# A change to a kernel

A Trainium2 kernel in raw Bass. Each change is traced through the code before it is run; then its result is given, and at the end why.

## The inputs

From the reference program:

~~~python
D_MODEL = 1024
BATCH = 1
SEQ = 512
DEPTH = 1
CONV_WIDTH = D_MODEL
CONV_TAPS = 3
POOL_WIDTH = D_MODEL
POOL_WINDOWS = (2, 4, 8, 16)
N_POOL_GROUPS = len(POOL_WINDOWS)
POOL_GROUP = POOL_WIDTH // N_POOL_GROUPS
N_BRANCHES = 2
IN_COLS = 3 * CONV_WIDTH + POOL_WIDTH + N_BRANCHES * D_MODEL
PEER_HEADS = 8
N_KEYS = 128
N_EXPERTS = N_KEYS * N_KEYS
PEER_TOPK = 16
QUERY_DIM = 256
HALF_QUERY = QUERY_DIM // 2
TOKEN_CHUNK = 128
EPS = 1e-6
kernel_name = "hybrid_shortconv_pool_peer_block"
_drawn_inputs = setup_inputs
def setup_inputs(seed: int = 0) -> dict:
    key = jax.random.key(seed)
    ks = jax.random.split(key, 18)
    f32 = jnp.float32
    L, D = DEPTH, D_MODEL
    nrm = lambda k, shape, sc: (jax.random.normal(k, shape, f32) * sc)
    return {
        "x": jax.random.normal(ks[0], (BATCH, SEQ, D), f32),
        "norm_mix_g": 1.0 + nrm(ks[1], (L, D), 0.02),
        "w_in": nrm(ks[2], (L, D, IN_COLS), D ** -0.5),
        "conv_w": nrm(ks[3], (L, CONV_TAPS, CONV_WIDTH), CONV_TAPS ** -0.5),
        "w_conv_out": nrm(ks[4], (L, CONV_WIDTH, D), CONV_WIDTH ** -0.5),
        "pool_w": nrm(ks[5], (L, N_POOL_GROUPS, POOL_GROUP, POOL_GROUP), POOL_GROUP ** -0.5),
        "pool_scale": 1.0 + nrm(ks[6], (L, POOL_WIDTH), 0.02),
        "w_pool_out": nrm(ks[7], (L, POOL_WIDTH, D), POOL_WIDTH ** -0.5),
        "w_out": nrm(ks[8], (L, D, D), D ** -0.5),
        "norm_ffn_g": 1.0 + nrm(ks[9], (L, D), 0.02),
        "w_query": nrm(ks[10], (L, D, PEER_HEADS * QUERY_DIM), D ** -0.5),
        "sub_keys": nrm(ks[11], (L, PEER_HEADS, 2, N_KEYS, HALF_QUERY), HALF_QUERY ** -0.5),
        "expert_u": nrm(ks[12], (L, N_EXPERTS, D), D ** -0.5),
        "expert_v": nrm(ks[13], (L, N_EXPERTS, D), 0.5),
        "norm_final_g": 1.0 + nrm(ks[14], (D,), 0.02),
    }
def setup_inputs(seed=0):
    import zlib
    import numpy as np
    out = dict(_drawn_inputs(seed))
    spreads = {}
    factors = {}
    for name, (base, spread) in spreads.items():
        noise = np.random.default_rng([zlib.crc32(name.encode()), seed]).standard_normal(out[name].shape)
        drawn = base * np.exp(spread * noise) if base else spread * noise
        out[name] = __import__('jax').numpy.asarray(drawn.astype(out[name].dtype))
    for name, factor in factors.items():
        out[name] = (out[name] * factor).astype(out[name].dtype)
    return out
~~~

## The kernel

This version passes the check below. Parts that the changes do not touch are left out, as marked.

~~~python
from contextlib import ExitStack
import numpy as np
import concourse.bass as bass
import concourse.mybir as mybir
F32, F32R, U32 = mybir.dt.float32, mybir.dt.float32r, mybir.dt.uint32
ALU, ACT, AX = mybir.AluOpType, mybir.ActivationFunctionType, mybir.AxisListType
P = 128
T = 512
D = 1024
NB = D // P
TAPS = 3
WINDOWS = (2, 4, 8, 16)
PAD = max(WINDOWS)
HEADS = 8
TOPK = 16
KEYS = 128
HALVES = 2 * HEADS
CHUNKS = T // P
UNITS = CHUNKS * HEADS
EPS = 1e-6
SLOTS = 4
LOWEST = -3.4028234663852886e38
N_IN, N_POOL = 4 * NB, len(WINDOWS)
AT_POOL = N_IN
AT_GATE = AT_POOL + N_POOL
AT_OUT = AT_GATE + 4 * NB
AT_QUERY = AT_OUT + NB
# ... lines 28 to 43 stand in the diff
USES_U = USES_QUERY + HALVES // SLOTS
USES_V = USES_U + U_STEPS
# ... lines 46 to 48 left out
def ds(i, n=1):
    return bass.ds(i, n)
class MemoryMap:
    def __init__(self, nc, at):
        self.nc, self.at = nc, at
    def __call__(self, name, shape, dtype=F32):
        size = 4 * int(np.prod(shape[1:]))
        tensor = self.nc.alloc_sbuf_tensor_at(name, shape, dtype, offset=self.at)
        self.at += (size + 31) // 32 * 32
        return tensor
class Chain:
    def __init__(self, engine, sem):
        self.engine, self.sem, self.count, self.base = engine, sem, 0, 0
    def enter(self, i, per_pass):
        self.start, self.per_pass, self.count = self.base + self.count, per_pass, 0
        self.base = i * per_pass + self.start
    def leave(self, passes):
        assert self.count == self.per_pass, (self.count, self.per_pass)
        self.base, self.count = self.start + passes * self.per_pass, 0
    def did(self, instruction):
        instruction.then_inc(self.sem, 1)
        self.count += 1
    def wait(self):
        self.engine.wait_ge(self.sem, self.base + self.count)
# ... lines 73 to 79 stand in the diff
        fixed = MemoryMap(nc, (nc.sbuf_base + 31) // 32 * 32)
        h_t = fixed("h_t", [P, NB, T])
# ... lines 82 to 84 left out
        xn_hi = fixed("xn_hi", [P, NB, T], F32R)
        xn_lo = fixed("xn_lo", [P, NB, T], F32R)
        scratch = fixed("scratch", [P, 2, T])
# ... lines 88 to 93 stand in the diff
        front = MemoryMap(nc, fixed.at)
        u_hi = front("u_hi", [P, NB, T], F32R)
        u_lo = front("u_lo", [P, NB, T], F32R)
        mix_hi = front("mix_hi", [P, NB, T], F32R)
        mix_lo = front("mix_lo", [P, NB, T], F32R)
        in_loop = MemoryMap(nc, front.at)
        c_sb = in_loop("c_sb", [P, T])
        z_pad = in_loop("z_pad", [P, TAPS - 1 + T])
        conv = in_loop("conv", [P, 2, T])
        u_f = in_loop("u_f", [P, T])
        p_pad = in_loop("p_pad", [P, PAD + T])
        sums = in_loop("sums", [P, 2, PAD + T])
        pool_f = in_loop("pool_f", [P, T])
# ... lines 107 to 109 left out
        merged_hi = gate_loop("merged_hi", [P, NB, T], F32R)
        merged_lo = gate_loop("merged_lo", [P, NB, T], F32R)
        sig_a = gate_loop("sig_a", [P, T])
        sig_b = gate_loop("sig_b", [P, T])
        peer = MemoryMap(nc, fixed.at)
        keys_t = peer("keys_t", [P, HALVES, KEYS])
# ... lines 116 to 129 stand in the diff
        cand = rest("cand", [P, 2, TOPK * TOPK])
        cand_less = rest("cand_less", [P, 2, TOPK * TOPK])
        keyed = rest("keyed", [P, 4, KEYS])
        top_c = rest("top_c", [P, 2, TOPK])
        pos = rest("pos", [P, 2, TOPK], U32)
        rank = rest("rank", [P, 2, 2, TOPK], U32)
        found = rest("found", [P, 2, 2, TOPK, TOPK])
        assert rest.at <= nc.sbuf_usable_end and gate_loop.at <= nc.sbuf_usable_end
        g_build = MemoryMap(nc, fixed.at)
        oh1 = g_build("oh1", [P, SLOTS, TOKENS_PER_GROUP, KEYS])
        oh2 = g_build("oh2", [P, SLOTS, TOKENS_PER_GROUP, KEYS])
# ... lines 141 to 151 stand in the diff
        def sem(name):
            return ctx.enter_context(nc.semaphore(name))
# ... lines 154 to 159 left out
        job_done = sem("job_done")
        bank_free = [sem(f"bank_free{b}") for b in range(SLOTS)]
# ... lines 162 to 167 left out
        xn_l = sem("xn_l")
        c_copied, p_copied = sem("c_copied"), sem("p_copied")
        uf_ready, uh_ready, ul_ready = sem("uf_ready"), sem("uh_ready"), sem("ul_ready")
        pf_ready, ph_ready, pl_ready = sem("pf_ready"), sem("ph_ready"), sem("pl_ready")
        mf_ready, mh_ready, ml_ready = sem("mf_ready"), sem("mh_ready"), sem("ml_ready")
        sigmoids = sem("sigmoids")
        gf_ready, gh_ready, gl_ready = sem("gf_ready"), sem("gh_ready"), sem("gl_ready")
        q_ready, scored, scores_ready = sem("q_ready"), sem("scored"), sem("scores_ready")
        act_ready = sem("act_ready")
        act_stored = [sem(f"act_stored{b}") for b in range(SLOTS)]
        shifted, exp_ready, gates_ready = sem("shifted"), sem("exp_ready"), sem("gates_ready")
        turned, turned_copied = sem("turned"), sem("turned_copied")
        onehots_ready, onehots_used = sem("onehots_ready"), sem("onehots_used")
        g_copied = sem("g_copied")
        g_stored = [sem(f"g_stored{k}") for k in range(2)]
        act_loaded = [sem(f"act_loaded{b}") for b in range(SLOTS)]
        g_loaded = sem("g_loaded")
# ... lines 185 to 190 stand in the diff
        block = ctx.enter_context(nc.Block())
        @block.sync
        def _(sp):
            def load_raw(source, k, n, slot):
                if not isinstance(n, int) or n >= SLOTS:
                    sp.wait_ge(lo_done, n - SLOTS + 1)
                sp.dma_start(w_raw[:, slot, :], source[ds(k), :, :].rearrange("o p d -> (o p) d")
                             ).then_inc(raw_loaded[slot], 16)
# ... lines 199 to 240 left out
        def _(pool):
            pool.memset(ones[:], 1.0).then_inc(consts, 1)
            pool.memset(z_pad[:, 0:TAPS - 1], 0.0).then_inc(consts, 1)
            pool.memset(p_pad[:, 0:PAD], 0.0).then_inc(consts, 1)
            pool.memset(ident[:], 0.0).then_inc(consts, 1)
            pool.iota(iota_rank[:], pattern=[[1, TOPK]], base=0, channel_multiplier=0).then_inc(consts, 1)
            pool.iota(iota_key[:], pattern=[[1, KEYS]], base=0, channel_multiplier=0,
                      allow_small_or_imprecise_dtypes=True).then_inc(consts, 1)
# ... lines 249 to 269 stand in the diff
                act.wait_ge(var_ready, count)
                act.activation(scratch[:, 0, :], row_stat[:], ACT.Sqrt).then_inc(root_ready, 1)
            def split_weight(n, slot, times):
                act.wait_ge(raw_loaded[slot], 16 * times)
                if not isinstance(n, int) or n >= SLOTS:
                    act.wait_ge(job_done, n - SLOTS + 1)
                act.activation(w_hi[:, slot, :], w_raw[:, slot, :], ACT.Copy).then_inc(hi_done, 1)
# ... lines 277 to 289 left out
            norm_hi(0)
            split_weight(2, 2, 1)
# ... lines 292 to 308 stand in the diff
                    j = 2 * g + jo
# ... lines 310 to 314 left out
                    act.activation(mix_hi[:, j, :], mixed_f[:], ACT.Copy).then_inc(mh_ready, 1)
# ... lines 316 to 332 left out
            with act.Fori(0, HALVES // SLOTS) as i:
                def copy_scores(b):
                    act.wait_ge(scored, SLOTS * i + (b + 1))
                    act.activation(scores[:, :, ds(SLOTS * i + b), :].rearrange("p c o n -> p c (o n)"),
                                   bank[4 + b][:].rearrange("p (c n) -> p c n", c=CHUNKS),
                                   ACT.Copy).then_inc(scores_ready, 1)
                for b in range(SLOTS):
                    act.wait_ge(job_done, SLOTS * i + (AT_QUERY + b + 1))
                    act.activation(q_sb[:, b, :], bank[b][:], ACT.Copy).then_inc(q_ready, 1)
                    split_weight(SLOTS * i + (AT_QUERY + SLOTS + b), b, i + (AT_QUERY // SLOTS + 2))
# ... lines 343 to 353 stand in the diff
                    act.wait_ge(g_stored[q // 8], 16 * s)
                act.wait_ge(onehots_used, GROUPS_PER_STEP * s + (SLOTS + q + 1))
                t = TOKENS_PER_GROUP * (q % 8)
                act.activation(g_sb[:, q // 8, :, t:t + TOKENS_PER_GROUP].rearrange("p e t -> p t e"),
                               bank[4 + q % SLOTS][:].rearrange("p (t e) -> p t e", e=KEYS),
                               ACT.Copy).then_inc(g_copied, 1)
# ... lines 360 to 369 left out
            act.wait_ge(shifted, 1)
            act.activation(best[:], best[:], ACT.Exp).then_inc(exp_ready, 1)
            for b in range(SLOTS):
# ... lines 373 to 379 stand in the diff
                g_step(s)
            with act.Fori(PLAIN_AT, U_STEPS - 1) as step:
                for b in range(SLOTS):
                    gelu_tile(step, b)
            def split_a(m, b):
                act.wait_ge(af_ready, m + 1)
                act.activation(a_hi[:, b, :], a_f[:, b % 2, :], ACT.Copy).then_inc(ah_ready, 1)
# ... lines 387 to 392 stand in the diff
                    split_a(SLOTS * g + b, b)
# ... lines 394 to 399 left out
        @block.tensor
# ... lines 401 to 424 stand in the diff
                if g >= 2:
                    pe.wait_ge(mf_ready, 2 * (g - 1))
                for jo in range(2):
                    to = bank[4 + 2 * (g % 2) + jo]
                    for ki in range(2):
                        hi, lo = k_block(w_hi, g, 2 * ki + jo), k_block(w_lo, g, 2 * ki + jo)
# ... lines 431 to 433 left out
                        last = pe.matmul(to[:], lo, x_hi, start=False, stop=ki == 1)
                last.then_inc(job_done, 1)
            with pe.Fori(0, NB) as i:
                for b, (a_h, a_l) in enumerate(((xn_hi, xn_lo), (xn_hi, xn_lo), (u_hi, u_lo), (mix_hi, mix_lo))):
                    if b == 2:
# ... lines 439 to 451 stand in the diff
                    pe.wait_ge(q_ready, SLOTS * i + (b + 1))
                    for c in range(CHUNKS):
                        last = pe.matmul(bank[4 + b][:, c * KEYS:(c + 1) * KEYS], q_sb[:, b, c * P:(c + 1) * P],
                                         keys_t[:, ds(SLOTS * i + b), :].rearrange("p o n -> p (o n)"),
# ... lines 456 to 477 stand in the diff
                for b in range(SLOTS):
                    u_tile(s + ONEHOT_AT, b)
                    for q in range(4 * b, 4 * b + 4):
                        pe.wait_ge(onehots_ready, GROUPS_PER_STEP * s + (q + 1))
                        pe.wait_ge(g_copied, GROUPS_PER_STEP * s + (q + 1))
                        for t in range(TOKENS_PER_GROUP):
                            last = pe.matmul(bank[4 + q % SLOTS][:, t * KEYS:(t + 1) * KEYS],
                                             oh1[:, q % SLOTS, t, :], oh2[:, q % SLOTS, t, :],
                                             start=True, stop=True)
                        last.then_inc(onehots_used, 1)
# ... lines 488 to 490 left out
            def v_tile(g, b, first=False, final=False):
                pe.wait_ge(lo_done, SLOTS * g + (AT_V + b + 1))
                pe.wait_ge(al_ready, SLOTS * g + (b + 1))
                for j in range(NB):
# ... lines 495 to 508 stand in the diff
                for b in range(SLOTS):
# ... lines 510 to 515 stand in the diff
                          ).then_inc(summed, 1)
        @block.vector
        def _(dve):
            chain = Chain(dve, dve_step)
            norms = [0]
            def split_weight(n, slot):
                dve.wait_ge(hi_done, n + 1)
                dve.tensor_tensor(w_lo[:, slot, :], w_raw[:, slot, :], w_hi[:, slot, :].bitcast(F32),
                                  ALU.subtract).then_inc(lo_done, 1)
# ... lines 525 to 553 left out
            for b in range(SLOTS):
                dve.sem_inc(bank_free[b], 1)
# ... lines 556 to 559 left out
            norm_apply(0, COL_G_MIX)
# ... lines 561 to 593 stand in the diff
                    chain.did(dve.tensor_tensor(sums[:, side, begin:], source[:, begin:],
                                                source[:, begin - width:PAD + T - width], ALU.add))
                    chain.wait()
# ... lines 597 to 599 left out
                chain.did(dve.scalar_tensor_tensor(pool_f[:], source[:, PAD:], 1.0 / window, p_pad[:, PAD:],
                                                   ALU.mult, ALU.subtract))
# ... lines 602 to 611 stand in the diff
                    in_block(i, window)
# ... lines 613 to 638 left out
            with dve.Fori(0, NB // SLOTS) as i:
                chain.enter(i, SLOTS)
                for b in range(SLOTS):
# ... lines 642 to 646 left out
                    dve.sem_inc(bank_free[b], 1)
                    chain.wait()
                    chain.did(dve.tensor_tensor(row_stat[:], row_stat[:], scratch[:, b % 2, :], ALU.add))
            chain.leave(NB // SLOTS)
            chain.wait()
            dve.sem_inc(h_ready, 1)
# ... lines 653 to 686 stand in the diff
                                            top_v[:, :, 1, :].unsqueeze(2).broadcast_to(shape), ALU.add))
# ... lines 688 to 700 left out
                chain.hold(held)
# ... lines 702 to 745 stand in the diff
                    for q in range(4 * b, 4 * b + 4):
                        dve.wait_ge(onehots_used, GROUPS_PER_STEP * s + (q + 1))
                        for t in range(TOKENS_PER_GROUP):
# ... lines 749 to 751 left out
                            last = dve.tensor_scalar(oh2[:, q % SLOTS, t, :], iota_key[:], e2_t[:, token],
# ... lines 753 to 761 stand in the diff
                    dve.wait_ge(g_loaded, 16 * g + 16)
# ... lines 763 to 767 left out
                dve.tensor_tensor(a_f[:, b % 2, :].rearrange("p (c t) -> p c t", t=PIECE),
                                  act_in[:, b, :].rearrange("p (c t) -> p c t", t=PIECE),
                                  g_in[:, :, b, :], ALU.mult).then_inc(af_ready, 1)
# ... lines 771 to 774 left out
            for b in range(SLOTS):
# ... lines 776 to 786 stand in the diff
            dve.wait_ge(summed, 2 * NB + 1)
            inverse_rms(bank[0][:])
            for j in range(NB):
                dve.scalar_tensor_tensor(out_sb[:, j, :], h_t[:, j, :],
                                         params[:, COL_G_FIN + j:COL_G_FIN + j + 1], row_stat[:],
                                         ALU.mult, ALU.mult).then_inc(out_ready, 1)
# ... lines 793 to 796 left out
def kernel(x, norm_mix_g, w_in, conv_w, w_conv_out, pool_w, pool_scale, w_pool_out, w_out, norm_ffn_g,
# ... lines 798 to 801 left out
    w = tiles(a["w_in"][0]).reshape(6, NB, P, D)
    by_block = lambda *parts: np.stack(parts, 1).reshape(-1, P, D)
# ... lines 804 to 806 left out
    arrays = {
        "x_t": a["x"][0].T.reshape(NB, P, T).transpose(1, 0, 2),
# ... lines 809 to 815 stand in the diff
        "query": tiles(a["w_query"][0]),
# ... lines 817 to 828 stand in the diff
    return np.ascontiguousarray(got.transpose(1, 0, 2).reshape(D, T).T).reshape(1, T, D)
~~~

## The check

Each version is built for the chip and then run in the instruction-level simulator with its race detector on. The run must end, and the outputs must be finite and agree with the reference within bounds. A version can fail by a data race, a semaphore race, a deadlock, NaN or inf, wrong values, a read of memory that it has not written, or a refusal by the build. The simulator fills memory that was never written with NaN and refuses most reads of bytes that still belong to an earlier tile. The race detector takes semaphore waits and drains, with what follows from them, as order. Queue order serves between TensorE's matmuls and transposes, except in the row-tile case below; on another engine it does not order a compute instruction's write after an earlier compute instruction's read, whatever the distance. It also counts as data races, when nothing orders them, two engines on one PSUM bank and 32-partition quadrant, reads included; two matmuls from different row tiles of one tiling mode into one bank and quadrant; and two Pool instructions in which different Q7 cores both read or both write the same 16 partitions, the cores being counted from each operand's start partition. A wait on an engine's compute instruction covers its earlier compute instructions. Most reads of SBUF or PSUM bytes last written under another tensor's name are refused, padding included.

## Change 1, to the kernel above

~~~diff
--- before.py
+++ after.py
@@ -28,16 +28,23 @@
 AT_U = AT_QUERY + HALVES
 AT_V = AT_U + KEYS
 N_TILES = AT_V + KEYS
-TOPK_STEPS = UNITS // 2
+GT = P
+DT = T - GT
+DENSE = slice(GT, T)
+PAIRS = HEADS * TOPK
+ROW_SLOTS = 4
+TOPK_STEPS = UNITS // 2 - 3
 ONEHOT_AT = TOPK_STEPS + 2
 TOKENS_PER_STEP = 64
-ONEHOT_STEPS = T // TOKENS_PER_STEP
+ONEHOT_STEPS = DT // TOKENS_PER_STEP
 PLAIN_AT = ONEHOT_AT + ONEHOT_STEPS
 U_STEPS = KEYS // SLOTS
 TOKENS_PER_GROUP = 4
 GROUPS_PER_STEP = TOKENS_PER_STEP // TOKENS_PER_GROUP
+ROWS_ONEHOT = 2 * 8
+ROWS_PLAIN = ROWS_ONEHOT + ONEHOT_STEPS * 4
 PIECE = 32
-N_PIECES = T // PIECE
+N_PIECES = DT // PIECE
 USES_GATE = NB
 USES_OUT = USES_GATE + NB
 USES_QUERY = USES_OUT + NB // SLOTS
@@ -73,7 +80,7 @@
     def hold(self, carrier):
         self.wait()
         self.engine.sem_inc(carrier, 1)
-def build(nc, x_t, params_d, w_in_d, pool_d, gate_d, w_out_d, query_d, keys_d, u_d, v_d, out_d,
+def build(nc, x_t, params_d, w_in_d, pool_d, gate_d, w_out_d, query_d, keys_d, u_d, v_d, u_rows, out_d,
           act_dram, g_dram):
     ctx = ExitStack()
     with ctx:
@@ -88,6 +95,7 @@
         row_stat = fixed("row_stat", [P, T])
         ones = fixed("ones", [P, P])
         ident = fixed("ident", [P, P])
+        ident_r = fixed("ident_r", [P, P], F32R)
         iota_key = fixed("iota_key", [P, KEYS])
         iota_rank = fixed("iota_rank", [P, TOPK], U32)
         params = fixed("params", [P, N_PARAMS])
@@ -116,14 +124,21 @@
         q_sb = peer("q_sb", [P, SLOTS, T])
         scores = peer("scores", [P, CHUNKS, HALVES, KEYS])
         rest = MemoryMap(nc, peer.at)
-        act_out = rest("act_out", [P, SLOTS, T])
-        e1_t = rest("e1_t", [P, T])
-        e2_t = rest("e2_t", [P, T])
-        gate_t = rest("gate_t", [P, T])
-        best = rest("best", [P, UNITS, TOPK])
-        e1 = rest("e1", [P, UNITS, TOPK])
-        e2 = rest("e2", [P, UNITS, TOPK])
-        denom = rest("denom", [P, UNITS])
+        act_out = rest("act_out", [P, SLOTS, DT])
+        e1_t = rest("e1_t", [P, DT])
+        e2_t = rest("e2_t", [P, DT])
+        gate_t = rest("gate_t", [P, DT])
+        best = rest("best", [P, CHUNKS, HEADS, TOPK])
+        e1 = rest("e1", [P, CHUNKS, HEADS, TOPK])
+        e2 = rest("e2", [P, CHUNKS, HEADS, TOPK])
+        denom = rest("denom", [P, CHUNKS, HEADS])
+        expert = rest("expert", [P, 2 * PAIRS + ROW_SLOTS], U32)
+        row_index = rest("row_index", [P, ROW_SLOTS], U32)
+        rows = rest("rows", [P, ROW_SLOTS, D])
+        x_tok = rest("x_tok", [P, D])
+        after_topk = MemoryMap(nc, rest.at)
+        out_tok = after_topk("out_tok", [P, D])
+        dots = after_topk("dots", [P, PAIRS])
         top_v = rest("top_v", [P, 2, 2, TOPK])
         top_i = rest("top_i", [P, 2, 2, TOPK], U32)
         less = rest("less", [P, 4, KEYS])
@@ -141,11 +156,11 @@
         g_sb = g_build("g_sb", [P, 2, KEYS, PIECE])
         assert g_build.at <= peer.at
         v_part = MemoryMap(nc, fixed.at)
-        act_in = v_part("act_in", [P, SLOTS, T])
+        act_in = v_part("act_in", [P, SLOTS, DT])
         g_in = v_part("g_in", [P, N_PIECES, SLOTS, PIECE])
-        a_f = v_part("a_f", [P, 2, T])
-        a_hi = v_part("a_hi", [P, SLOTS, T], F32R)
-        a_lo = v_part("a_lo", [P, SLOTS, T], F32R)
+        a_f = v_part("a_f", [P, 2, DT])
+        a_hi = v_part("a_hi", [P, SLOTS, DT], F32R)
+        a_lo = v_part("a_lo", [P, SLOTS, DT], F32R)
         assert v_part.at <= peer.at
         out_sb = MemoryMap(nc, fixed.at)("out_sb", [P, NB, T])
         bank = [ctx.enter_context(nc.psum_tensor(f"bank{b}", [P, T], F32)) for b in range(8)]
@@ -185,6 +200,13 @@
         af_ready, ah_ready, al_ready = sem("af_ready"), sem("ah_ready"), sem("al_ready")
         acc_done = sem("acc_done")
         h2_ready, out_ready, out_stored = sem("h2_ready"), sem("out_ready"), sem("out_stored")
+        ident_ready = sem("ident_ready")
+        x_turned, x_tok_ready = sem("x_turned"), sem("x_tok_ready")
+        rows_loaded = [sem(f"rows_loaded{k}") for k in range(ROW_SLOTS)]
+        wait_carried = sem("wait_carried")
+        rows_used = sem("rows_used")
+        dots_gelu = sem("dots_gelu")
+        tok_done = sem("tok_done")
         var_ready, root_ready = sem("var_ready"), sem("root_ready")
         held = sem("held")
         dve_step = sem("dve_step")
@@ -249,21 +271,35 @@
             pool.wait_ge(consts, 6)
             pool.affine_select(out=ident[:], in_=ident[:], compare_op=ALU.not_equal, fill=1.0, base=0,
                                pattern=[[-1, P]], channel_multiplier=1).then_inc(consts, 1)
-            def store_activations(step):
-                for b in range(SLOTS):
+            def gather(table, r, slot):
+                pool.wait_ge(rows_used, r + 1)
+                pool.sem_inc(wait_carried, 1)
+                pool.indirect_dma_start(out=rows[:, slot, :], out_offset=None,
+                                        in_=table.rearrange("a p d -> (a p) d"),
+                                        in_offset=bass.IndirectOffsetOnAxis(ap=row_index[:, slot:slot + 1], axis=0)
+                                        ).then_inc(rows_loaded[slot], 16)
+            def store_activations(step, gathers=0, at=0):
+                for b in range(SLOTS):
+                    for k in range(gathers * b, gathers * (b + 1)):
+                        gather(u_rows, at + k, k % ROW_SLOTS)
                     pool.wait_ge(act_ready, SLOTS * step + (b + 1))
                     pool.dma_start(act_dram[ds(SLOTS * step + b), :, :].rearrange("o p t -> (o p) t"),
                                    act_out[:, b, :]).then_inc(act_stored[b], 16)
-            with pool.Fori(0, ONEHOT_AT) as step:
+            with pool.Fori(0, TOPK_STEPS) as step:
                 store_activations(step)
+            with pool.Fori(0, 2) as s:
+                store_activations(s + TOPK_STEPS, 2, 8 * s)
             with pool.Fori(0, ONEHOT_STEPS) as s:
-                store_activations(s + ONEHOT_AT)
+                store_activations(s + ONEHOT_AT, 1, 4 * s + ROWS_ONEHOT)
                 for k in range(2):
                     pool.wait_ge(g_copied, GROUPS_PER_STEP * s + (SLOTS + GROUPS_PER_STEP // 2 * (k + 1)))
                     pool.dma_start(g_dram[:, ds(2 * s + k), :, :].rearrange("p o e t -> p (o e) t"),
                                    g_sb[:, k, :, :]).then_inc(g_stored[k], 16)
-            with pool.Fori(PLAIN_AT, U_STEPS) as step:
-                store_activations(step)
+            with pool.Fori(0, U_STEPS - PLAIN_AT) as s:
+                store_activations(s + PLAIN_AT, 2, 8 * s + ROWS_PLAIN)
+            with pool.Fori(0, PAIRS // ROW_SLOTS) as g:
+                for slot in range(ROW_SLOTS):
+                    gather(v_d, ROW_SLOTS * g + (PAIRS + slot), slot)
         @block.scalar
         def _(act):
             def root(count):
@@ -292,17 +328,17 @@
             split_weight(3, 3, 1)
             with act.Fori(0, NB) as i:
                 act.wait_ge(job_done, SLOTS * i + 1)
-                act.activation(c_sb[:], bank[0][:], ACT.Copy).then_inc(c_copied, 1)
+                act.activation(p_pad[:, PAD:], bank[0][:], ACT.Copy).then_inc(p_copied, 1)
                 split_weight(SLOTS * i + 4, 0, i + 2)
+                act.wait_ge(job_done, SLOTS * i + 2)
+                act.activation(c_sb[:], bank[1][:], ACT.Copy).then_inc(c_copied, 1)
                 split_weight(SLOTS * i + 5, 1, i + 2)
+                act.wait_ge(pf_ready, i + 1)
+                act.activation(mix_hi[:, ds(i), :], pool_f[:], ACT.Copy).then_inc(ph_ready, 1)
                 split_weight(SLOTS * i + 6, 2, i + 2)
+                split_weight(SLOTS * i + 7, 3, i + 2)
                 act.wait_ge(uf_ready, i + 1)
                 act.activation(u_hi[:, ds(i), :], u_f[:], ACT.Copy).then_inc(uh_ready, 1)
-                act.wait_ge(job_done, SLOTS * i + 4)
-                act.activation(p_pad[:, PAD:], bank[3][:], ACT.Copy).then_inc(p_copied, 1)
-                split_weight(SLOTS * i + 7, 3, i + 2)
-                act.wait_ge(pf_ready, i + 1)
-                act.activation(mix_hi[:, ds(i), :], pool_f[:], ACT.Copy).then_inc(ph_ready, 1)
             for g in range(N_POOL):
                 act.wait_ge(job_done, AT_POOL + g + 1)
                 for jo in range(2):
@@ -343,11 +379,14 @@
                     if b >= 1:
                         copy_scores(b - 1)
                 copy_scores(SLOTS - 1)
+            for k in range(2):
+                act.wait_ge(x_turned, k + 1)
+                act.activation(x_tok[:, k * T:(k + 1) * T], bank[4 + k][:], ACT.Copy).then_inc(x_tok_ready, 1)
             def gelu_tile(step, b):
                 act.wait_ge(job_done, SLOTS * step + (AT_U + b + 1))
                 if not isinstance(step, int) or step > 0:
                     act.wait_ge(act_stored[b], 16 * step)
-                act.activation(act_out[:, b, :], bank[b][:], ACT.Gelu).then_inc(act_ready, 1)
+                act.activation(act_out[:, b, :], bank[b][:, DENSE], ACT.Gelu).then_inc(act_ready, 1)
                 split_weight(SLOTS * step + (AT_U + SLOTS + b), b, step + (AT_U // SLOTS + 2))
             def copy_g(s, q):
                 if q % 8 == 0 and not isinstance(s, int):
@@ -373,7 +412,7 @@
                 gelu_tile(TOPK_STEPS + 1, b)
             for k, turned_to in enumerate((e1_t, e2_t, gate_t)):
                 act.wait_ge(turned, k + 1)
-                act.activation(turned_to[:], bank[4 + k][:], ACT.Copy).then_inc(turned_copied, 1)
+                act.activation(turned_to[:], bank[4 + k][:, 0:DT], ACT.Copy).then_inc(turned_copied, 1)
             act.sem_inc(g_copied, SLOTS)
             g_step(0)
             with act.Fori(1, ONEHOT_STEPS) as s:
@@ -387,6 +426,8 @@
             for b in range(SLOTS):
                 gelu_tile(U_STEPS - 1, b)
                 split_a(b, b)
+            act.wait_ge(rows_used, ROW_SLOTS + PAIRS)
+            act.activation(dots[:], dots[:], ACT.Gelu).then_inc(dots_gelu, 1)
             with act.Fori(1, KEYS // SLOTS) as g:
                 for b in range(SLOTS):
                     split_weight(SLOTS * g + (AT_V + b), b, g + (AT_V // SLOTS + 1))
@@ -401,24 +442,26 @@
         def _(pe):
             def k_block(tensor, slot, k):
                 return tensor[:, slot, k * P:(k + 1) * P]
-            def tile_product(n, b, uses, act_hi, act_lo):
+            def tile_product(n, b, uses, act_hi, act_lo, parts=None, base=0, tokens=slice(0, T)):
                 pe.wait_ge(lo_done, n + 1)
                 pe.wait_ge(bank_free[b], uses)
                 for k in range(NB):
+                    if parts is not None:
+                        pe.wait_ge(parts, base + k + 1)
                     hi, lo = k_block(w_hi, b, k), k_block(w_lo, b, k)
-                    pe.matmul(bank[b][:], hi, act_hi[:, k, :], start=k == 0, stop=False)
-                    pe.matmul(bank[b][:], hi, act_lo[:, k, :], start=False, stop=False)
-                    last = pe.matmul(bank[b][:], lo, act_hi[:, k, :], start=False, stop=k == NB - 1)
+                    out = bank[b][:, tokens]
+                    pe.matmul(out, hi, act_hi[:, k, tokens], start=k == 0, stop=False)
+                    pe.matmul(out, hi, act_lo[:, k, tokens], start=False, stop=False)
+                    last = pe.matmul(out, lo, act_hi[:, k, tokens], start=False, stop=k == NB - 1)
                 last.then_inc(job_done, 1)
             pe.wait_ge(consts, 7)
             for j in range(NB):
                 pe.wait_ge(squared, j + 1)
                 pe.matmul(bank[4][:], ones[:], scratch[:, j % 2, :], start=j == 0, stop=j == NB - 1
                           ).then_inc(summed, 1)
-            pe.wait_ge(xn_l, NB)
             with pe.Fori(0, NB) as i:
                 for b in range(SLOTS):
-                    tile_product(SLOTS * i + b, b, i + 1, xn_hi, xn_lo)
+                    tile_product(SLOTS * i + b, b, i + 1, xn_hi, xn_lo, xn_l if b == 0 else None)
             pe.wait_ge(pl_ready, NB)
             for g in range(N_POOL):
                 pe.wait_ge(lo_done, AT_POOL + g + 1)
@@ -439,13 +482,12 @@
                         pe.wait_ge(ul_ready, NB)
                         pe.wait_ge(ml_ready, NB)
                     tile_product(SLOTS * i + (AT_GATE + b), b, i + (USES_GATE + 1), a_h, a_l)
-            pe.wait_ge(gl_ready, NB)
             with pe.Fori(0, NB // SLOTS) as i:
                 for b in range(SLOTS):
-                    tile_product(SLOTS * i + (AT_OUT + b), b, i + (USES_OUT + 1), merged_hi, merged_lo)
+                    tile_product(SLOTS * i + (AT_OUT + b), b, i + (USES_OUT + 1), merged_hi, merged_lo,
+                                 gl_ready if b == 0 else None)
             pe.wait_ge(h_ready, NB + 1)
             pe.matmul(bank[4][:], ones[:], row_stat[:], start=True, stop=True).then_inc(summed, 1)
-            pe.wait_ge(xn_l, 2 * NB)
             pe.wait_ge(keys_loaded, 16)
             with pe.Fori(0, HALVES // SLOTS) as i:
                 def score(b):
@@ -456,22 +498,30 @@
                                          start=True, stop=True)
                     last.then_inc(scored, 1)
                 for b in range(SLOTS):
-                    tile_product(SLOTS * i + (AT_QUERY + b), b, i + (USES_QUERY + 1), xn_hi, xn_lo)
+                    tile_product(SLOTS * i + (AT_QUERY + b), b, i + (USES_QUERY + 1), xn_hi, xn_lo,
+                                 xn_l if b == 0 else None, NB)
                     if b >= 1:
                         score(b - 1)
                 score(SLOTS - 1)
+            pe.wait_ge(scores_ready, HALVES)
+            pe.wait_ge(ident_ready, 1)
+            for k in range(2):
+                for j in range(4 * k, 4 * k + 4):
+                    at = bank[4 + k][:, (j - 4 * k) * P:(j - 4 * k + 1) * P]
+                    pe.matmul(at, xn_hi[:, j, 0:GT], ident_r[:], start=True, stop=False)
+                    last = pe.matmul(at, xn_lo[:, j, 0:GT], ident_r[:], start=False, stop=True)
+                last.then_inc(x_turned, 1)
             def u_tile(step, b):
-                tile_product(SLOTS * step + (AT_U + b), b, step + (USES_U + 1), xn_hi, xn_lo)
+                tile_product(SLOTS * step + (AT_U + b), b, step + (USES_U + 1), xn_hi, xn_lo, tokens=DENSE)
             with pe.Fori(0, ONEHOT_AT) as step:
                 for b in range(SLOTS):
                     u_tile(step, b)
-            pe.wait_ge(scores_ready, HALVES)
+            pe.wait_ge(x_tok_ready, 2)
             pe.wait_ge(gates_ready, 1)
             for k, tensor in enumerate((e1, e2, best)):
-                for c in range(CHUNKS):
-                    last = pe.transpose(bank[4 + k][:, c * P:(c + 1) * P],
-                                        tensor[:, c * HEADS:(c + 1) * HEADS, :].rearrange("p u r -> p (u r)"),
-                                        ident[:])
+                for c in range(1, CHUNKS):
+                    last = pe.transpose(bank[4 + k][:, (c - 1) * P:c * P],
+                                        tensor[:, c, :, :].rearrange("p h r -> p (h r)"), ident[:])
                 last.then_inc(turned, 1)
             pe.sem_inc(onehots_used, SLOTS)
             with pe.Fori(0, ONEHOT_STEPS) as s:
@@ -495,14 +545,12 @@
                     if first and j < SLOTS:
                         pe.wait_ge(bank_free[j], USES_V + 1)
                     hi, lo = k_block(w_hi, b, j), k_block(w_lo, b, j)
-                    pe.matmul(bank[j][:], hi, a_hi[:, b, :], start=first, stop=False)
-                    pe.matmul(bank[j][:], hi, a_lo[:, b, :], start=False, stop=False)
-                    last = pe.matmul(bank[j][:], lo, a_hi[:, b, :], start=False, stop=final)
-                    if final:
-                        last.then_inc(acc_done, 1)
-                if not final:
-                    last.then_inc(job_done, 1)
-            pe.wait_ge(g_copied, SLOTS + T // TOKENS_PER_GROUP)
+                    out = bank[j][:, DENSE]
+                    pe.matmul(out, hi, a_hi[:, b, :], start=first, stop=False)
+                    pe.matmul(out, hi, a_lo[:, b, :], start=False, stop=False)
+                    last = pe.matmul(out, lo, a_hi[:, b, :], start=False, stop=final)
+                last.then_inc(job_done, 1)
+            pe.wait_ge(g_copied, SLOTS + DT // TOKENS_PER_GROUP)
             for b in range(SLOTS):
                 v_tile(0, b, first=b == 0)
             with pe.Fori(1, KEYS // SLOTS - 1) as g:
@@ -510,6 +558,9 @@
                     v_tile(g, b)
             for b in range(SLOTS):
                 v_tile(KEYS // SLOTS - 1, b, final=b == SLOTS - 1)
+            pe.wait_ge(tok_done, 1)
+            for j in range(NB):
+                pe.transpose(bank[j][:, 0:GT], out_tok[:, j * P:(j + 1) * P], ident[:]).then_inc(acc_done, 1)
             for j in range(NB):
                 pe.wait_ge(squared, 2 * NB + j + 1)
                 pe.matmul(bank[0][:], ones[:], scratch[:, j % 2, :], start=j == 0, stop=j == NB - 1
@@ -561,33 +612,11 @@
             for b in range(1, SLOTS):
                 split_weight(b, b)
             dve.wait_ge(consts, 7)
+            dve.tensor_copy(ident_r[:], ident[:]).then_inc(ident_ready, 1)
             def in_block(i, window):
                 tap = lambda k: params[:, ds(TAPS * i + (COL_CONV + k))]
-                dve.wait_ge(c_copied, i + 1)
+                dve.wait_ge(p_copied, i + 1)
                 dve.sem_inc(bank_free[0], 1)
-                dve.wait_ge(job_done, SLOTS * i + 2)
-                chain.did(dve.tensor_tensor(z_pad[:, TAPS - 1:], bank[1][:], c_sb[:], ALU.mult))
-                split_weight(SLOTS * i + 4, 0)
-                chain.wait()
-                dve.sem_inc(bank_free[1], 1)
-                chain.did(dve.tensor_scalar(conv[:, 0, :], z_pad[:, 0:T], tap(0), None, ALU.mult))
-                chain.wait()
-                chain.did(dve.scalar_tensor_tensor(conv[:, 1, :], z_pad[:, 1:1 + T], tap(1), conv[:, 0, :],
-                                                   ALU.mult, ALU.add))
-                chain.wait()
-                chain.did(dve.scalar_tensor_tensor(conv[:, 0, :], z_pad[:, 2:2 + T], tap(2), conv[:, 1, :],
-                                                   ALU.mult, ALU.add))
-                split_weight(SLOTS * i + 5, 1)
-                dve.wait_ge(job_done, SLOTS * i + 3)
-                chain.wait()
-                dve.tensor_tensor(u_f[:], bank[2][:], conv[:, 0, :], ALU.mult).then_inc(uf_ready, 1)
-                split_weight(SLOTS * i + 6, 2)
-                dve.wait_ge(uh_ready, i + 1)
-                dve.sem_inc(bank_free[2], 1)
-                dve.tensor_tensor(u_lo[:, ds(i), :], u_f[:], u_hi[:, ds(i), :].bitcast(F32), ALU.subtract
-                                  ).then_inc(ul_ready, 1)
-                dve.wait_ge(p_copied, i + 1)
-                dve.sem_inc(bank_free[3], 1)
                 source, width, side = p_pad[:], 1, 0
                 while width < window:
                     begin = 2 * width - 1
@@ -602,10 +631,33 @@
                 chain.wait()
                 dve.tensor_tensor(pool_f[:, 0:window], edge[:, 0:window], p_pad[:, PAD:PAD + window],
                                   ALU.subtract).then_inc(pf_ready, 1)
-                split_weight(SLOTS * i + 7, 3)
+                split_weight(SLOTS * i + 4, 0)
                 dve.wait_ge(ph_ready, i + 1)
                 dve.tensor_tensor(mix_lo[:, ds(i), :], pool_f[:], mix_hi[:, ds(i), :].bitcast(F32),
                                   ALU.subtract).then_inc(pl_ready, 1)
+                split_weight(SLOTS * i + 5, 1)
+                dve.wait_ge(c_copied, i + 1)
+                dve.sem_inc(bank_free[1], 1)
+                dve.wait_ge(job_done, SLOTS * i + 3)
+                chain.did(dve.tensor_tensor(z_pad[:, TAPS - 1:], bank[2][:], c_sb[:], ALU.mult))
+                split_weight(SLOTS * i + 6, 2)
+                chain.wait()
+                dve.sem_inc(bank_free[2], 1)
+                chain.did(dve.tensor_scalar(conv[:, 0, :], z_pad[:, 0:T], tap(0), None, ALU.mult))
+                chain.wait()
+                chain.did(dve.scalar_tensor_tensor(conv[:, 1, :], z_pad[:, 1:1 + T], tap(1), conv[:, 0, :],
+                                                   ALU.mult, ALU.add))
+                chain.wait()
+                chain.did(dve.scalar_tensor_tensor(conv[:, 0, :], z_pad[:, 2:2 + T], tap(2), conv[:, 1, :],
+                                                   ALU.mult, ALU.add))
+                dve.wait_ge(job_done, SLOTS * i + 4)
+                chain.wait()
+                dve.tensor_tensor(u_f[:], bank[3][:], conv[:, 0, :], ALU.mult).then_inc(uf_ready, 1)
+                split_weight(SLOTS * i + 7, 3)
+                dve.wait_ge(uh_ready, i + 1)
+                dve.sem_inc(bank_free[3], 1)
+                dve.tensor_tensor(u_lo[:, ds(i), :], u_f[:], u_hi[:, ds(i), :].bitcast(F32), ALU.subtract
+                                  ).then_inc(ul_ready, 1)
             for g, window in enumerate(WINDOWS):
                 with dve.Fori(2 * g, 2 * g + 2) as i:
                     chain.enter(i - 2 * g, 4 + (window.bit_length() - 1) + 2)
@@ -653,34 +705,29 @@
             dve.wait_ge(summed, NB + 1)
             inverse_rms(bank[4][:])
             norm_apply(NB, COL_G_FFN)
-            with dve.Fori(0, HALVES // SLOTS) as i:
-                for b in range(SLOTS):
-                    dve.wait_ge(q_ready, SLOTS * i + (b + 1))
-                    dve.sem_inc(bank_free[b], 1)
-                    split_weight(SLOTS * i + (AT_QUERY + SLOTS + b), b)
             def u_split(step, b):
                 dve.wait_ge(act_ready, SLOTS * step + (b + 1))
                 dve.sem_inc(bank_free[b], 1)
                 split_weight(SLOTS * step + (AT_U + SLOTS + b), b)
-            def retrieve(i, split):
-                table = scores[:].rearrange("p c q n -> p (c q) n")
+            def retrieve(h, c, split):
                 halves = [(k, k // 2, k % 2) for k in range(4)]
                 row = lambda k: keyed[:, k, :]
-                chain.did(dve.tensor_copy(keyed[:], table[:, ds(4 * i, 4), :]))
+                chain.did(dve.tensor_copy(keyed[:].rearrange("p (u h) n -> p u h n", u=2),
+                                          scores[:, c:c + 2, ds(2 * h, 2), :]))
                 chain.hold(held)
-                for k, u, h in halves:
-                    chain.did(dve.max(top_v[:, u, h, 0:8], row(k)))
+                for k, u, half in halves:
+                    chain.did(dve.max(top_v[:, u, half, 0:8], row(k)))
                 chain.hold(held)
-                for k, u, h in halves:
-                    chain.did(dve.max_index(top_i[:, u, h, 0:8], top_v[:, u, h, 0:8], row(k)))
-                    chain.did(dve.match_replace(less[:, k, :], top_v[:, u, h, 0:8], row(k), LOWEST))
+                for k, u, half in halves:
+                    chain.did(dve.max_index(top_i[:, u, half, 0:8], top_v[:, u, half, 0:8], row(k)))
+                    chain.did(dve.match_replace(less[:, k, :], top_v[:, u, half, 0:8], row(k), LOWEST))
                 split(0)
                 chain.hold(held)
-                for k, u, h in halves:
-                    chain.did(dve.max(top_v[:, u, h, 8:16], less[:, k, :]))
+                for k, u, half in halves:
+                    chain.did(dve.max(top_v[:, u, half, 8:16], less[:, k, :]))
                 chain.hold(held)
-                for k, u, h in halves:
-                    chain.did(dve.max_index(top_i[:, u, h, 8:16], top_v[:, u, h, 8:16], less[:, k, :]))
+                for k, u, half in halves:
+                    chain.did(dve.max_index(top_i[:, u, half, 8:16], top_v[:, u, half, 8:16], less[:, k, :]))
                 shape = [P, 2, TOPK, TOPK]
                 chain.did(dve.tensor_tensor(cand[:].rearrange("p u (a b) -> p u a b", a=TOPK),
                                             top_v[:, :, 0, :].unsqueeze(3).broadcast_to(shape),
@@ -702,44 +749,79 @@
                 for u in range(2):
                     chain.did(dve.max_index(pos[:, u, 8:16], unit(u)[:, 8:16], cand_less[:, u, :]))
                 chain.wait()
-                chain.did(dve.tensor_copy(best[:, ds(2 * i, 2), :], top_c[:]))
+                chain.did(dve.tensor_copy(best[:, c:c + 2, ds(h), :], top_c[:].unsqueeze(2)))
                 chain.did(dve.tensor_single_scalar(rank[:, 0, :, :], pos[:], 4, ALU.logical_shift_right))
                 chain.did(dve.tensor_single_scalar(rank[:, 1, :, :], pos[:], TOPK - 1, ALU.bitwise_and))
                 chain.wait()
-                for h in range(2):
-                    chain.did(dve.tensor_tensor(found[:, h], rank[:, h].unsqueeze(3).broadcast_to(shape),
+                for half in range(2):
+                    chain.did(dve.tensor_tensor(found[:, half], rank[:, half].unsqueeze(3).broadcast_to(shape),
                                                 iota_rank[:].unsqueeze(1).unsqueeze(1).broadcast_to(shape),
                                                 ALU.is_equal))
                 split(3)
                 chain.wait()
-                for h in range(2):
-                    chain.did(dve.tensor_tensor(found[:, h], found[:, h],
-                                                top_i[:, :, h, :].unsqueeze(2).broadcast_to(shape), ALU.mult))
-                chain.wait()
-                for h, to in enumerate((e1, e2)):
-                    chain.did(dve.tensor_reduce(to[:, ds(2 * i, 2), :], found[:, h], AX.X, ALU.add))
+                for half in range(2):
+                    chain.did(dve.tensor_tensor(found[:, half], found[:, half],
+                                                top_i[:, :, half, :].unsqueeze(2).broadcast_to(shape), ALU.mult))
+                chain.wait()
+                for half, to in enumerate((e1, e2)):
+                    chain.did(dve.tensor_reduce(to[:, c:c + 2, ds(h), :].rearrange("p c o r -> p c (o r)"),
+                                                found[:, half], AX.X, ALU.add))
+            def q_split(i, b):
+                dve.wait_ge(q_ready, SLOTS * i + b + 1)
+                dve.sem_inc(bank_free[b], 1)
+                split_weight(AT_QUERY + SLOTS * (i + 1) + b, b)
+            for b in range(SLOTS):
+                q_split(0, b)
+            for i, (h, c) in enumerate(((0, 0), (0, 2), (1, 0)), 1):
+                dve.wait_ge(scores_ready, SLOTS)
+                retrieve(h, c, lambda b: q_split(i, b))
+                chain.wait()
+            retrieve(1, 2, lambda b: u_split(0, b))
+            chain.wait()
             dve.wait_ge(scores_ready, HALVES)
-            with dve.Fori(0, TOPK_STEPS) as i:
-                chain.enter(i, 41)
-                retrieve(i, lambda b: u_split(i, b))
-                chain.wait()
-            chain.leave(TOPK_STEPS)
-            first_best = best[:, :, 0:1]
-            chain.did(dve.tensor_copy(denom[:], first_best.rearrange("p u o -> p (u o)")))
+            with dve.Fori(2, HEADS) as h:
+                chain.enter(h - 2, 2 * 41)
+                for k in range(2):
+                    retrieve(h, 2 * k, lambda b: u_split(2 * h + (k - 3), b))
+                    chain.wait()
+            chain.leave(HEADS - 2)
+            flat = lambda tensor: tensor[:, 0, :, :].rearrange("p h r -> p (h r)")
+            for k in range(2):
+                chain.did(dve.scalar_tensor_tensor(expert[:, k * PAIRS:(k + 1) * PAIRS], flat(e2), float(KEYS),
+                                                   flat(e1), ALU.mult, ALU.add))
             chain.wait()
-            dve.tensor_tensor(best[:], best[:], denom[:].unsqueeze(2).broadcast_to([P, UNITS, TOPK]),
-                              ALU.subtract).then_inc(shifted, 1)
+            chain.did(dve.tensor_copy(expert[:, 2 * PAIRS:], expert[:, 0:ROW_SLOTS]))
+            chain.did(dve.tensor_copy(row_index[:], expert[:, 0:ROW_SLOTS]))
+            chain.wait()
+            dve.sem_inc(rows_used, ROW_SLOTS)
+            over_ranks = lambda tensor: tensor[:].unsqueeze(3).broadcast_to([P, CHUNKS, HEADS, TOPK])
+            chain.did(dve.tensor_copy(denom[:].unsqueeze(3), best[:, :, :, 0:1]))
+            chain.wait()
+            dve.tensor_tensor(best[:], best[:], over_ranks(denom), ALU.subtract).then_inc(shifted, 1)
+            def use_row(r, slot, times, use):
+                dve.wait_ge(rows_loaded[slot], 16 * times)
+                dve.tensor_copy(row_index[:, slot:slot + 1], expert[:, ds(r + ROW_SLOTS)])
+                use(r, slot).then_inc(rows_used, 1)
+            def dot(r, slot):
+                return dve.scalar_tensor_tensor(rows[:, slot, :], rows[:, slot, :], 1.0, x_tok[:], ALU.mult, ALU.mult,
+                                                accum_out=dots[:, ds(r)])
+            def u_dots(s, b, per_tile, at):
+                for k in range(per_tile * b, per_tile * (b + 1)):
+                    use_row(SLOTS * per_tile * s + (at + k), k % ROW_SLOTS,
+                            per_tile * s + (at // ROW_SLOTS + k // ROW_SLOTS + 1), dot)
+            dve.wait_ge(x_tok_ready, 2)
             for b in range(SLOTS):
                 u_split(TOPK_STEPS, b)
+                u_dots(0, b, 2, 0)
             dve.wait_ge(exp_ready, 1)
             chain.did(dve.tensor_reduce(denom[:], best[:], AX.X, ALU.add))
             chain.wait()
             chain.did(dve.reciprocal(denom[:], denom[:]))
             chain.wait()
-            dve.tensor_tensor(best[:], best[:], denom[:].unsqueeze(2).broadcast_to([P, UNITS, TOPK]),
-                              ALU.mult).then_inc(gates_ready, 1)
+            dve.tensor_tensor(best[:], best[:], over_ranks(denom), ALU.mult).then_inc(gates_ready, 1)
             for b in range(SLOTS):
                 u_split(TOPK_STEPS + 1, b)
+                u_dots(0, b, 2, 8)
             dve.wait_ge(turned_copied, 3)
             with dve.Fori(0, ONEHOT_STEPS) as s:
                 for b in range(SLOTS):
@@ -753,9 +835,11 @@
                                                      gate_t[:, token], ALU.is_equal, ALU.mult)
                         last.then_inc(onehots_ready, 1)
                     u_split(s + ONEHOT_AT, b)
-            with dve.Fori(PLAIN_AT, U_STEPS - 1) as step:
-                for b in range(SLOTS):
-                    u_split(step, b)
+                    u_dots(s, b, 1, ROWS_ONEHOT)
+            with dve.Fori(0, U_STEPS - 1 - PLAIN_AT) as s:
+                for b in range(SLOTS):
+                    u_split(s + PLAIN_AT, b)
+                    u_dots(s, b, 2, ROWS_PLAIN)
             def mask(m, g, b):
                 dve.wait_ge(act_loaded[b], 16 * g + 16)
                 if b == 0:
@@ -776,11 +860,27 @@
                 mask(b, 0, b)
                 u_split(U_STEPS - 1, b)
                 mask_lo(b, b)
+                u_dots(0, b, 2, PAIRS - 8)
+            def accumulate(r, slot):
+                return dve.scalar_tensor_tensor(out_tok[:], rows[:, slot, :], dots[:, ds(r - PAIRS)], out_tok[:],
+                                                ALU.mult, ALU.add)
+            def v_row(g, b):
+                dve.wait_ge(rows_used, ROW_SLOTS * g + (PAIRS + b))
+                use_row(ROW_SLOTS * (g - 1) + (PAIRS + b), b, g + PAIRS // ROW_SLOTS, accumulate)
+            dve.wait_ge(dots_gelu, 1)
+            chain.did(dve.tensor_tensor(dots[:], dots[:], flat(best), ALU.mult))
+            chain.did(dve.memset(out_tok[:], 0.0))
+            chain.wait()
             with dve.Fori(1, KEYS // SLOTS) as g:
                 for b in range(SLOTS):
                     mask(SLOTS * g + b, g, b)
                     split_weight(SLOTS * g + (AT_V + b), b)
                     mask_lo(SLOTS * g + b, b)
+                    v_row(g, b)
+            for b in range(SLOTS):
+                v_row(KEYS // SLOTS, b)
+            dve.wait_ge(rows_used, ROW_SLOTS + 2 * PAIRS)
+            dve.sem_inc(tok_done, 1)
             for j in range(NB):
                 dve.wait_ge(acc_done, j + 1)
                 dve.tensor_tensor(h_t[:, j, :], bank[j][:], h_t[:, j, :], ALU.add).then_inc(h2_ready, 1)
@@ -809,7 +909,7 @@
         "params": np.concatenate([per_channel(a["norm_mix_g"][0]), per_channel(a["norm_ffn_g"][0]),
                                   per_channel(a["norm_final_g"]), per_channel(a["pool_scale"][0]),
                                   conv_cols, inv_count], 1),
-        "w_in": by_block(w[1], w[2], w[0], w[3]),
+        "w_in": by_block(w[3], w[1], w[2], w[0]),
         "pool": np.concatenate([pool_tiles, np.zeros_like(pool_tiles)], 2),
         "gate": by_block(w[4], w[5], tiles(a["w_conv_out"][0]), tiles(a["w_pool_out"][0])),
         "w_out": tiles(a["w_out"][0]),
@@ -817,12 +917,13 @@
         "keys": a["sub_keys"][0].transpose(3, 0, 1, 2).reshape(P, HALVES, KEYS),
         "u": a["expert_u"][0].reshape(KEYS, KEYS, NB, P).transpose(1, 3, 2, 0).reshape(KEYS, P, D),
         "v": a["expert_v"][0].reshape(KEYS, KEYS, D).transpose(1, 0, 2),
+        "u_rows": a["expert_u"][0].reshape(KEYS, KEYS, D).transpose(1, 0, 2),
     }
     arrays = {k: np.ascontiguousarray(v) for k, v in arrays.items()}
     nc = bacc.Bacc("TRN2", target_bir_lowering=False, num_devices=1)
     aps = [nc.dram_tensor(k, v.shape, F32, kind="ExternalInput").ap() for k, v in arrays.items()]
     out = nc.dram_tensor("out", (P, NB, T), F32, kind="ExternalOutput").ap()
-    act_dram = nc.dram_tensor("act_dram", (KEYS, P, T), F32, kind="Internal").ap()
+    act_dram = nc.dram_tensor("act_dram", (KEYS, P, DT), F32, kind="Internal").ap()
     g_dram = nc.dram_tensor("g_dram", (P, N_PIECES, KEYS, PIECE), F32, kind="Internal").ap()
     build(nc, *aps, out, act_dram, g_dram)
     got = run_bass_kernel_spmd(nc, [arrays], core_ids=[0]).results[0]["out"]
~~~

### Trace

1. The diff, hunk by hunk.
- Constants: GT=128, DT=384, PAIRS=128, ROW_SLOTS=4, TOPK_STEPS=13, ONEHOT_AT=15, ONEHOT_STEPS=6, PLAIN_AT=21, ROWS_ONEHOT=16, ROWS_PLAIN=40, N_PIECES=12.
- `build` gains `u_rows`; new `ident_r` (F32R).
- `rest`: DT-wide buffers, new `expert`, `row_index`, `rows`, `x_tok`. `out_tok` and `dots` lie over `top_v` and the buffers after it.
- `v_part` narrowed to DT; new semaphores.
- Pool: `gather` by indirect DMA through `row_index` into `rows`, with `rows_used`, `wait_carried`, `rows_loaded`.
- ACT: input loop reordered (bank 0 to `p_pad`, bank 1 to `c_sb`); `x_tok` copies from banks 4 and 5; DENSE slices; Gelu on `dots`.
- PE: per-block waits `parts`; `xn` turned into banks 4 and 5; three-chunk transposes; `out_tok` transposed into `bank[j][:, 0:GT]`; `acc_done` moved there.
- DVE: `in_block` reordered; `retrieve(h, c, ...)`; `use_row`, `dot`, `accumulate`, `v_row`.
- Host: `w_in` order, `u_rows`, `act_dram` width.

2. Input loop. The new `w_in` order puts the pool block in bank 0, c in bank 1, its partner in bank 2 and the gate in bank 3, matching `bank[0]` to `p_pad`, `bank[1]` to `c_sb`, `bank[2]*c_sb`, `bank[3]*conv`.
- Does ACT overwrite `p_pad` in trip 1 under DVE's trip-0 reads? ACT trip 0 ends with `wait_ge(uf_ready, 1)`, a DVE instruction after all `p_pad` reads and after the `c_sb` read. That covers both buffers.
- `pool_f` in trip 1: the read for `mix_lo` precedes the `chain.did` on `z_pad`, which `chain.wait()` awaits. ACT's read is covered by `ph_ready`.
- `u_f` in trip 1: `u_lo` reads it at the end of trip 0, and trip 1's chain waits on later `sums` instructions.
- `lo_done` counts stay in the order 4, 5, 6, 7. For a cycle: ACT split 5 needs `job_done` 2; DVE waits `ph_ready`, which ACT gives after split 5 and `pf_ready`; `pf_ready` precedes DVE split 4. ACT split 7 needs job 4 only. Nothing waits in a ring.

3. `parts`. Trip 0, b=0 waits `xn_l >= k+1` for k=0..7, reaching 8 as the removed wait did. The query loop uses base NB and reaches 16; `gl_ready` reaches 8. Tiles b=1..3 follow on the same queue.

4. Retrieval counts. The splits are q_split 0..3 (query trips), `u_split(0)` in `retrieve(1, 2)`, then `2*h + (k-3)` for h=2..7, giving 1..12. Steps 13 and 14 follow by hand, 15..20 in the one-hot loop, 21..30 in the plain loop, and 31 last. `scores_ready >= 4` covers halves 0..3, that is heads 0 and 1. The per-pass count 41 depends on left-out lines; the changed lines keep the number of `chain.did` calls.

5. Banks 4 and 5. PE waits `scores_ready >= HALVES` before writing them. ACT reads after `x_turned`. PE's next write (the transposes) waits `x_tok_ready >= 2`. Each 128-column pair has start then stop before the next start, so the cleared written-bits belong to finished groups.

6. Row numbering. Pool: loop one gives r = 0..15, with slots k%4. One-hot gives `4*s + 16 + b` = 16..39. Plain has 11 trips, `8*s + 40 + k` = 40..127. V gives 128..255. DVE: 0..7, 8..15, 16..39, 40..119 (10 trips), `PAIRS - 8` gives 120..127, and `v_row` g=1..32 gives 128..255. `times` = r//4+1: r=0 gives 1, r=4 gives 2, r=16 gives 5, r=120 gives 31, r=128 gives 33, r=255 gives 64. `expert` index `r + 4` reaches 259 of 260 columns, all written. `rows_used` ends at 4+256=260, equal to `ROW_SLOTS + 2 * PAIRS`.

7. Can the `row_index` rewrite meet the gather that reads it? `use_row(0, 0)` waits `rows_loaded[0] >= 16`, the full completion of gather 0, then writes `row_index[:, 0:1]`. Gather 4 waits `rows_used >= 5`, incremented by `dot(0)`, which comes after the copy on DVE, and a wait on an engine's compute instruction covers its earlier compute instructions. The same wait frees `rows[:, 0]`. One DMA per slot is in flight on each `rows_loaded`. The first four gathers wait 1..4, met by `sem_inc(rows_used, 4)` after `chain.wait()`. Whether the detector carries the Pool wait to the DMA's index read through `sem_inc(wait_carried, 1)` the Trainium skill does not say; the printed wait stands before the DMA in the Pool queue.

8. Deadlock across Pool, ACT, DVE? Pool step 13, b=0: gathers 0 and 1, then the store waits `act_ready`. ACT's Gelu needs `act_stored` of step 12, issued earlier. DVE does `u_split(13, 0)` then rows 0 and 1. At b=2, gathers 4 and 5 need dots 0 and 1, done at b=0. In step 31, ACT waits `rows_used >= 132` after its four tiles; DVE's dots 120..127 need gathers that need only earlier dots and stores of step 31. The V gathers 128..131 need 129..132, then `dots_gelu` releases DVE. No cycle appears.

9. Aliased `out_tok` and `dots`. `dots` begins 4096 bytes into the retrieval scratch, and its first write follows the `chain.wait()` after the last retrieve. Every column 0..127 is written through `accum_out` before ACT's Gelu at `rows_used >= 132`. `out_tok` is set by `memset` before the first `accumulate`. No read of stale names.

10. `accumulate` chain. Row 128 (g=1, b=0) waits `rows_used >= 132`, after `chain.wait()` on the memset. Row 129 waits 133 = 4+128+1, the increment of row 128. Row 255 (g=32, b=3) waits 128+128+3=259, the count after row 254. Each read-modify-write of `out_tok` is ordered.

11. Final transposes. Is the dense sum in columns 128..511 disturbed? The transposes follow the last V matmul on the PE queue; per the Trainium skill, "PSUM — Partial Sum Buffer", a first-matmul flag clears bits and leaves data. They wait `tok_done`. DVE reads `bank[j]` after `acc_done >= j+1`, with PE then on bank j+1. All 512 columns are written. The final tile's extra `job_done` increment is waited on by no printed line.

12. Values. `u_rows[a, p]` = expert `p*128 + a`, flat index `a*128 + p`. The index is `e2*128 + e1`, so the row is expert `e1*128 + e2`, and `v` has the same layout. The fp32 result up to 16383 is exact. `flat(best)` holds the gates at column h*16+rank, as `dots` does.

13. Space. `rest` grows by `rows` 16384, `x_tok` 4096, `expert` 1056, `row_index` 32, `ident_r` 512, and shrinks by 2048+1536: net 18496 bytes. Visible total: fixed 55296 plus constants about 2100, peer 49152, rest head 38624, scratch about 13600, near 160 KiB. The weight slots (about 48 KiB if three of [P, 4, D]) are declared in left-out lines: 49152 more gives about 207900 against roughly 212992. Lines 82 to 84 and the size of `params` are not printed, so the byte sum cannot be closed.

14. Weighing. No certain fault follows from the printed lines. Remaining doubts are the tight space, the indirect DMA's operand rules, and the ordering of the index read. The riskiest new access is the gather's read of `row_index` against the unsignalled `tensor_copy`, closed by `use(r, slot).then_inc(rows_used, 1)` with `pool.wait_ge(rows_used, r + 1)`. The forecast is a pass.

Verdict before the run: it passes the check (chance of passing: 60 in 100).

### Result

The version passed the check.

## Why change 1 passed

A near version failed with a data race:

~~~text
RaceCondition: Single-core race (core 0)
WRITE(product_95) without proper synchronization with prior op WRITE(product_95) which is DVE instruction #1015, but this WRITE is only synchronized with DVE instructions through #1011.
[cut]
~~~

From that version to this one:

~~~diff
--- before.py
+++ after.py
@@ -138,5 +138,4 @@
         x_tok = rest("x_tok", [P, D])
         after_topk = MemoryMap(nc, rest.at)
-        product = after_topk("product", [P, D])
         out_tok = after_topk("out_tok", [P, D])
         dots = after_topk("dots", [P, PAIRS])
@@ -205,4 +204,5 @@
         x_turned, x_tok_ready = sem("x_turned"), sem("x_tok_ready")
         rows_loaded = [sem(f"rows_loaded{k}") for k in range(ROW_SLOTS)]
+        wait_carried = sem("wait_carried")
         rows_used = sem("rows_used")
         dots_gelu = sem("dots_gelu")
@@ -274,4 +274,5 @@
             def gather(table, r, slot):
                 pool.wait_ge(rows_used, r + 1)
+                pool.sem_inc(wait_carried, 1)
                 pool.indirect_dma_start(out=rows[:, slot, :], out_offset=None,
                                         in_=table.rearrange("a p d -> (a p) d"),
@@ -803,5 +804,5 @@
                 use(r, slot).then_inc(rows_used, 1)
             def dot(r, slot):
-                return dve.scalar_tensor_tensor(product[:], rows[:, slot, :], 1.0, x_tok[:], ALU.mult, ALU.mult,
+                return dve.scalar_tensor_tensor(rows[:, slot, :], rows[:, slot, :], 1.0, x_tok[:], ALU.mult, ALU.mult,
                                                 accum_out=dots[:, ds(r)])
             def u_dots(s, b, per_tile, at):
~~~

The exposed place is `dot`, a DVE instruction with a [P, D] output. In the near version every `dot` wrote the one buffer `product[:]`, and `use_row` waits only on `rows_loaded[slot]`. For rows 0 and 1 the gathers need `rows_used >= 1` and `>= 2`, both met by `dve.sem_inc(rows_used, ROW_SLOTS)`, so the wait on `rows_loaded[1]` between the two writes does not cover the first. The message reports a write of `product_95` after DVE write #1015, synchronized only through #1011; `dot` is the only instruction that names `product`, so both writes are `dot` calls, though the message does not give their rows. The rule comes from the message and the check's text: two DVE writes of the same bytes need a wait or an explicit drain between them, and queue order does not serve.

The passing line writes in place, `dve.scalar_tensor_tensor(rows[:, slot, :], rows[:, slot, :], ...)`. Consecutive dots hit different slots, and reuse of a slot is chained: dot r lifts `rows_used` to r+5, gather r+4 waits `pool.wait_ge(rows_used, r + 1)` = r+5, and dot r+4 waits `rows_loaded[slot]`. No printed line reads `product`; only `accum_out=dots[:, ds(r)]` is used, so the values likely did not depend on that race (not run). The added `wait_carried` lines touch no `product` bytes.

The trace in hindsight. Step 13 has false figures: `ident_r` is declared in `fixed`, so `rest` grows by 17984 bytes; the head of `rest` is 38592 bytes, the retrieval scratch is 13312, and the step's own total of about 158800 bytes is near 155 KiB, not 160 KiB. Step 2 says that ACT split 7 needs job 4 only, but it also waits on `raw_loaded[3]`. Neither slip changes the forecast. Step 7 decided it: "The same wait frees `rows[:, 0]`" is the chain that orders the in-place write, though the step never asked why `dot` needs a separate output per slot. Step 9 covered the first writes of `dots` and `out_tok`. Step 4 rested on left-out lines for the count 41, step 11 on printed lines only for the extra `job_done` increment, and step 13 on guessed weight-slot sizes. The result settles space, the legality of the indirect DMA's operands in the build, and the detector's acceptance of the index read. It does not show whether `wait_carried` is needed, and it settles nothing about the chip.

To carry over. When a repeated DVE instruction is run for its `accum_out` and its main output is discarded, check where that output lands: one shared scratch needs a wait or an explicit drain between one write and the next, while a ring slot is ordered by the slot's own release and load semaphores if the load waits for that instruction's release and the slot's next use waits for the load.
